# A change to a kernel

A Trainium2 kernel in raw Bass. Each change is traced through the code before it is run; then its result is given, and at the end why.

## The inputs

From the reference program:

~~~python
D_MODEL = 1024
BATCH = 1
SEQ = 512
DEPTH = 2
HEAD_DIM = 64
N_HEADS_DIL = 6
N_HEADS_DSA = 4
N_HEADS_MLA = 6
MIX_WIDTH = (N_HEADS_DIL + N_HEADS_DSA + N_HEADS_MLA) * HEAD_DIM
DILATIONS = ((128, 1), (512, 4), (2048, 16))
IDX_HEADS = 8
IDX_DIM = 64
DSA_TOPK = 256
Q_BLOCK = 128
MLA_Q_RANK = 256
MLA_KV_RANK = 128
MLA_NOPE = 64
MLA_ROPE = 32
MLA_V = 64
ROPE_THETA = 10000.0
N_BUCKETS = 32
MAX_DISTANCE = 2048
N_BIAS_HEADS = N_HEADS_DIL + N_HEADS_DSA
N_EXPERTS = 64
TOP_K = 8
EXPERT_FF = 256
SHARED_FF = 256
ROUTED_SCALE = 2.5
MOE_BLOCK = 128
DN_ALPHA = (2 * DEPTH) ** 0.25
DN_BETA = (8 * DEPTH) ** -0.25
LN_EPS = 1e-5
RMS_EPS = 1e-6
IN_SIZES = (
    N_HEADS_DIL * HEAD_DIM, N_HEADS_DIL * HEAD_DIM, N_HEADS_DIL * HEAD_DIM,
    N_HEADS_DSA * HEAD_DIM, N_HEADS_DSA * HEAD_DIM, N_HEADS_DSA * HEAD_DIM,
    IDX_HEADS * IDX_DIM, IDX_DIM, IDX_HEADS,
    MLA_Q_RANK, MLA_KV_RANK, MLA_ROPE,
)
VALUE_SEGMENTS = (2, 5)
IN_WIDTH = sum(IN_SIZES)
~~~

The reference program's inputs, by name, type and shape:

~~~text
x: float32 [1, 512, 1024]
positions: int32 [1, 512]
w_in: float32 [2, 1024, 2920]
mla_q_norm: float32 [2, 256]
mla_w_uq: float32 [2, 256, 576]
mla_kv_norm: float32 [2, 128]
mla_w_ukv: float32 [2, 128, 768]
w_out: float32 [2, 1024, 1024]
ln1_g: float32 [2, 1024]
ln1_b: float32 [2, 1024]
router_w: float32 [2, 1024, 64]
router_bias: float32 [2, 64]
exp_w1: float32 [2, 64, 1024, 256]
exp_w3: float32 [2, 64, 1024, 256]
exp_w2: float32 [2, 64, 256, 1024]
sh_w1: float32 [2, 1024, 256]
sh_w3: float32 [2, 1024, 256]
sh_w2: float32 [2, 256, 1024]
ln2_g: float32 [2, 1024]
ln2_b: float32 [2, 1024]
rel_bias: float32 [32, 10]
~~~

## The kernel

This version passes the check below. Parts that the changes do not touch are left out, as marked.

~~~python
import math
from contextlib import ExitStack
import numpy as np
import concourse.bass as bass
import concourse.mybir as mybir
from concourse.alu_op_type import AluOpType as ALU
F32 = mybir.dt.float32
I32 = mybir.dt.int32
F32R = mybir.dt.float32r
BF16 = mybir.dt.bfloat16
ACT = mybir.ActivationFunctionType
AX = mybir.AxisListType
P = 128
D, SEQ, DEPTH = 1024, 512, 2
NT = SEQ // P
KD = D // P
HD = 64
H_DIL, H_DSA, H_MLA = 6, 4, 6
# ... lines 19 to 21 left out
RQ, RKV, NOPE, ROPE = 256, 128, 64, 32
MQ = NOPE + ROPE
N_BUCKETS, MAX_DISTANCE = 32, 2048
NE, TOPK, FF, SFF = 64, 8, 256, 256
ROUTED_SCALE = 2.5
ALPHA = (2 * DEPTH) ** 0.25
# ... lines 28 to 32 left out
CAP = P
MAX_PASSES = -(-SEQ // CAP)
# ... lines 35 to 38 left out
PART = 8
# ... lines 40 to 56 left out
SPAN = P + SEQ - 1
# ... lines 58 to 96 left out
def _named(ctx, nc, names):
    return {n: ctx.enter_context(nc.semaphore(n)) for n in names.split()}
# ... lines 99 to 112 left out
def _setup(nc, d, sb):
    with ExitStack() as ctx:
        S = _named(ctx, nc, "consts_in x_in table_in positions_in bias_psum bias_row bias_row_out flip0_in flip1_in flip2_in flip3_in flip4_in mask_in bias_turned bias_out bias_stored "
                            "angle quarter sines numbers first_in")
# ... lines 117 to 128 left out
        ps = ctx.enter_context(nc.psum_tensor("ps_bias", [P, 2, 512], F32))
        ps_f = [ctx.enter_context(nc.psum_tensor(f"ps_flip{i}", [P, 512], F32)) for i in range(4)]
        half = (SPAN + 1) // 2
        x_in = d["x"].rearrange("o (t p) m -> p (o t) m", p=P)
        with nc.Block() as block:
            @block.sync
            def _(sp):
# ... lines 136 to 161 left out
            def _(pool):
                pool.sem_inc(sb["out_stored"], 16 * NT)
            @block.tensor
            def _(pe):
                pe.wait_ge(S["table_in"], 48)
                for c in range(2):
                    pe.matmul(ps[0:10, c, 0:half], raw[:], onehot[:, c * half:(c + 1) * half],
                              start=True, stop=True).then_inc(S["bias_psum"], 1)
                pe.wait_ge(S["consts_in"], 32)
                for h in range(10):
                    if h % 2 == 0:
                        pe.wait_ge(S[f"flip{h // 2}_in"], 16)
                    if h >= 4:
                        pe.wait_ge(S["bias_out"], h - 3)
                    pe.matmul(ps_f[h % 4][:], once[:, 0:P], flipped[:, h, :], start=True, stop=True
                              ).then_inc(S["bias_turned"], 1)
            @block.vector
            def _(dve):
# ... lines 180 to 186 left out
                dve.tensor_copy(sb["number"][:], once[:, P:P + CAP]).then_inc(S["numbers"], 1)
                dve.tensor_copy(sb["ones"][:], once[:, P + CAP:]).then_inc(S["numbers"], 1)
# ... lines 189 to 195 left out
                steps = 1 + NT
# ... lines 197 to 217 left out
            def _(act):
                act.wait_ge(S["quarter"], 1)
                act.activation(sb["rope"][:], ang[:], ACT.Sin).then_inc(S["sines"], 1)
                for h in range(10):
                    act.wait_ge(S["bias_turned"], h + 1)
                    act.copy(bias[:, h, :], ps_f[h % 4][:]).then_inc(S["bias_out"], 1)
# ... lines 224 to 239 left out
def _projections(nc, d, sb, l):
# ... lines 241 to 248 left out
    with ExitStack() as ctx:
        S = _named(ctx, nc, "w_in w_hi w_lo xT_lo small_in unit_made unit_out rel_used "
                            "squares mean_squares root latent_ready dve_step q_roped k_roped pool_step kr_zero rest_zero")
# ... lines 252 to 272 left out
        ps = [ctx.enter_context(nc.psum_tensor(f"pp{i}", [P, 512], F32)) for i in range(BANKS1)]
        x_sb = sb["x"]
# ... lines 275 to 281 left out
        with nc.Block() as block:
            @block.sync
            def _(sp):
                w = d["w_in"][bass.ds(l, 1)].rearrange("o (p k) c -> p (o k) c", k=KD)
                def chunk(c):
                    if c >= 2:
                        sp.wait_ge(S["w_lo"], c)
                    c0, n = CHUNKS[c]
                    sp.dma_start(wbuf[:, :, 0:n], w[:, :, c0:c0 + n]).then_inc(S["w_in"], 16)
                chunk(1)
                sp.dma_start(g_q[:], d["mla_q_norm"][bass.ds(l, 1)].rearrange("o (j p) -> p (o j)", p=P), allow_slow_non_contiguous=True).then_inc(S["small_in"], 16)
                sp.dma_start(g_kv[:], d["mla_kv_norm"][bass.ds(l, 1)].rearrange("o (j p) -> p (o j)", p=P), allow_slow_non_contiguous=True).then_inc(S["small_in"], 16)
                sp.dma_start(w_uq[:], d["mla_w_uq"][bass.ds(l, 1)].rearrange("o (j p) c -> p (o j) c", p=P)).then_inc(S["small_in"], 16)
                sp.dma_start(w_ukv[:].rearrange("p h a c -> p (h a c)"),
                             d["mla_w_ukv"][bass.ds(l, 1)].rearrange("o p c -> p (o c)")).then_inc(S["small_in"], 16)
                for c in range(2, len(CHUNKS)):
                    if c == len(CHUNKS) - 1:
                        sp.wait_ge(sb["out_stored"], (l + 1) * (16 * NT))
                    chunk(c)
            @block.tensor
            def _(pe):
                waited = set()
                for u, x in enumerate(units):
# ... lines 305 to 316 left out
                    elif kind in ("rest", "dv", "sv"):
                        t = x[-1]
                        n = CHUNKS[c][1]
                        rows = slice(t * P, (t + 1) * P)
# ... lines 321 to 328 left out
                    elif kind in ("ik", "iq", "dqk", "sqk"):
                        m = x[1] % 2 if kind != "ik" else 0
                        cols = slice(m * P, (m + 1) * P)
# ... lines 332 to 375 left out
            def halves(c):
# ... lines 377 to 383 left out
            def _(act):
# ... lines 385 to 454 left out
            def _(dve):
                steps = 0
                def step(i):
                    nonlocal steps
                    i.then_inc(S["dve_step"], 1)
                    steps += 1
                    dve.wait_ge(S["dve_step"], steps)
# ... lines 462 to 515 left out
            def _(pool):
                steps = 0
                def step(i):
                    nonlocal steps
                    i.then_inc(S["pool_step"], 1)
                    steps += 1
                    pool.wait_ge(S["pool_step"], steps)
                half = ROPE // 2
# ... lines 524 to 542 left out
def _attention(nc, d, sb, l):
    heads = ([("mla", h) for h in range(H_MLA)] + [("dil", h) for h in range(H_DIL)]
             + [("dsa", h) for h in range(H_DSA)])
    column = {"dil": 0, "dsa": H_DIL, "mla": H_DIL + H_DSA}
    units = [(kind, h, i) for kind, h in heads for i in range(NT)]
    NU = len(units)
    NS, NP, NTB = 3, 3, 2
    PADS = 4
    with ExitStack() as ctx:
        S = _named(ctx, nc, "scores_made logits_out probs_out turned probsT_out heads_made head_out "
                            "pen_added recips w_out_in bias_in pad_zero q_padded")
# ... lines 554 to 562 left out
        ps_t = [ctx.enter_context(nc.psum_tensor(f"ps_t{i}", [P, 512], F32)) for i in range(NTB)]
# ... lines 564 to 569 left out
        def q_of(kind, h, i):
            cols = slice(i * P, (i + 1) * P)
# ... lines 572 to 589 left out
        with nc.Block() as block:
            @block.sync
            def _(sp):
                sp.dma_start(bias[:], d["bias_tiles"]).then_inc(S["bias_in"], 16)
                sp.dma_start(sb["w_out"][:], d["w_out"][bass.ds(l, 1)].rearrange("o (p k) c -> p (o k) c", k=KD)
                             ).then_inc(S["w_out_in"], 16)
                sp.wait_ge(S["w_out_in"], 16)
            @block.tensor
            def _(pe):
# ... lines 599 to 633 left out
            def _(dve):
# ... lines 635 to 660 left out
            def _(act):
# ... lines 662 to 678 left out
            def _(pool):
# ... lines 680 to 704 left out
NORM_SEMS = "row_sum mean variance variance_eps deviation inverse centred"
# ... lines 706 to 711 left out
def _norm_mean(dve, S, st, t):
    dve.wait_ge(S["row_sum"], t + 1)
    dve.tensor_scalar(st[:, 1, t:t + 1], st[:, 0, t:t + 1], -1.0 / D, None, ALU.mult).then_inc(S["mean"], 1)
# ... lines 715 to 718 left out
def _norm_variance(dve, S, st, t):
    dve.wait_ge(S["variance"], t + 1)
    dve.tensor_scalar(st[:, 3, t:t + 1], st[:, 2, t:t + 1], 1.0 / D, LN_EPS, ALU.mult, ALU.add).then_inc(S["variance_eps"], 1)
def _norm_scale(dve, S, st, shift, out, t, done):
    dve.wait_ge(S["deviation"], t + 1)
    dve.reciprocal(st[:, 4, t:t + 1], st[:, 3, t:t + 1]).then_inc(S["inverse"], 1)
    dve.wait_ge(S["inverse"], t + 1)
# ... lines 726 to 735 stand in the diff
        w_out, w_out_hi, w_out_lo = sb["w_out"], sb["w_out_hi"], sb["w_out_lo"]
        r = T("r", [P, 2, D])
        junk = T("junk3", [P, D], BF16)
        st = T("st3", [P, 5, NT])
        gain, shift = T("gain1", [P, D]), T("shift1", [P, D])
        x1T = T("x1T", [P, KD, SEQ])
# ... lines 742 to 746 left out
        left, gate, place = sel, e, sel
        top8 = T("top8r", [P, NT, 8])
        gsum = T("gsum", [P, 2, NT])
        cnt = T("cnt", [P, MAX_PASSES])
        ps = lambda name, shape: ctx.enter_context(nc.psum_tensor(name, shape, F32))
# ... lines 752 to 756 left out
        ident, earlier, ones = sb["ident"][:], square[:, 0:P], square[:, P:2 * P]
        x_sb, o_sb = sb["x"], sb["o"]
        up_bank = [flat_a[:, 0:512], flat_a[:, 512:1024], ps_mix[:, 0:512], ps_mix[:, 512:1024]]
        hot, index, expert_gate = sb["hot"], sb["index"], sb["gate"]
        number, absent = sb["number"][:], sb["ones"]
        with nc.Block() as block:
            @block.sync
            def _(sp):
# ... lines 765 to 788 left out
            def _(pool):
                pool.memset(sb["rows"][:], 0.0).then_inc(S["rows_cleared"], 1)
                pool.wait_ge(S["rows_cleared"], 1)
                pool.wait_ge(S["x1_out"], 16 * NT)
                for k in range(FIRST):
                    pool.wait_ge(S["index_ready"], k + 1)
                    pool.indirect_dma_start(sb["rows"][0:CAP, k, :], None, d["x1_rows"],
                                            bass.IndirectOffsetOnAxis(ap=index[0:CAP, k, 0:1], axis=0),
                                            bounds_check=SEQ - 1, oob_is_err=False).then_inc(S[f"rows{k}_in"], 16)
                for k in range(FIRST):
                    pool.wait_ge(S[f"rows{k}_in"], 16)
            @block.tensor
            def _(pe):
# ... lines 802 to 808 left out
                def mix(t):
# ... lines 810 to 812 left out
                    for k in range(KD):
# ... lines 814 to 816 left out
                        for c in range(2):
                            out, cols = ps_mix[:, c * 512:(c + 1) * 512], slice(c * 512, (c + 1) * 512)
# ... lines 819 to 851 left out
                def pick(k):
                    pe.wait_ge(S["hot_ready"], k + 1)
                    pe.wait_ge(S["tokens"], 3)
                    if k >= 2:
                        pe.wait_ge(S["index_ready"], k - 1)
                    out = flat_x[0:CAP, (k % 2) * 512:(k % 2) * 512 + PART]
                    for t in range(NT):
                        pe.matmul(out, hot[:, k % 2, t, :], sb["parts"][:, t, k, :], start=(t == 0), stop=False)
                    pe.matmul(out, absent[:, 0:CAP], absent[:, CAP:CAP + PART], start=False, stop=True
                              ).then_inc(S["picked_made"], 1)
# ... lines 862 to 891 left out
            def _(act):
# ... lines 893 to 923 left out
            def _(dve):
                steps = 0
                def step(i):
                    nonlocal steps
                    i.then_inc(S["route_step"], 1)
                    steps += 1
                    dve.wait_ge(S["route_step"], steps)
# ... lines 931 to 993 left out
                posm = sb["posm"]
# ... lines 995 to 997 left out
                def hots(k):
                    if k >= 2:
                        dve.wait_ge(S["picked_made"], k - 1)
                    dve.tensor_tensor(hot[:, k % 2], number.unsqueeze(1).to_broadcast([P, NT, CAP]),
                                      posm[:, :, k:k + 1].to_broadcast([P, NT, CAP]), ALU.is_equal).then_inc(S["hot_ready"], 1)
                def indices(k):
                    dve.wait_ge(S["picked_made"], k + 1)
                    got = flat_x[0:CAP, (k % 2) * 512:(k % 2) * 512 + PART]
                    dve.tensor_reduce(expert_gate[0:CAP, k:k + 1], got[:, GATES:GATES + 3], AX.X, ALU.add)
                    with nc.allow_low_precision(reason="sums of two whole numbers below 2**14"):
                        dve.tensor_reduce(index[0:CAP, k, :], got[:, 0:GATES].rearrange("p (v q) -> p v q", q=2),
                                          AX.X, ALU.add).then_inc(S["index_ready"], 1)
                def gated(m):
                    dve.wait_ge(S["silu_out"], m + 1)
                    dve.wait_ge(S["up_made"], 2 * m + 2)
                    dve.tensor_tensor(act_out[:, m, :], up_bank[m + 2], act_out[:, m, :], ALU.mult).then_inc(S["gated"], 1)
# ... lines 1014 to 1017 left out
                indices(1)
                hots(3)
                gated(0)
                indices(2)
                step(dve.tensor_reduce(cnt[:, 0:1], ps_c[:, 0:NE], AX.X, ALU.max))
                step(dve.tensor_scalar(cnt[:, 1:2], cnt[:, 0:1], float(CAP), 1.0, ALU.is_gt, ALU.add))
# ... lines 1024 to 1067 stand in the diff
def _load_up(sp, d, sb, l, e, landed):
    up = _expert_weights(d)[0]
    for j in range(2):
        sp.dma_start(sb["w13"][e][:, j], up[j][bass.ds(l * NE + e, 1)].rearrange("o p k f -> p (o k) f")).then_inc(landed, 16)
def _load_down(sp, d, sb, l, e, landed):
    down = _expert_weights(d)[1]
    sp.dma_start(sb["w2"][e], down[bass.ds(l * NE + e, 1)].rearrange("o p j c -> p (o j) c")).then_inc(landed, 16)
# ... lines 1075 to 1086 stand in the diff
        w2, w2_lo = sb["w2"] + [w2_last[:]], sb["w2_lo"] + [w2_last_lo[:]]
        w13_hi = T("w13_hi", [P, 2, KD, FF], F32R)
        w2_hi = T("w2_hi", [P, 2, 2, D], F32R)
        hot, index, gate = sb["hot"], sb["index"], sb["gate"]
        rows = sb["rows"]
        chunk = sb["w_chunk"][:].rearrange("p k c -> p (k c)")
        silu = chunk[:, 0:2 * FF].rearrange("p (s c) -> p s c", s=2)
        hidden = silu
# ... lines 1095 to 1115 stand in the diff
                        sp.dma_start(w13[x.slot][:, 0], w1[e].rearrange("o p k f -> p (o k) f")).then_inc(S[f"up{x.slot}_in"], 16)
                        sp.dma_start(w13[x.slot][:, 1], w3[e].rearrange("o p k f -> p (o k) f")).then_inc(S[f"up{x.slot}_in"], 16)
                    if x.has(-SLOTS):
# ... lines 1119 to 1133 stand in the diff
                    pool.wait_ge(S["index_ready"], x.n - FIRST + 1)
                    if x.n_at_least(SLOTS):
                        pool.wait_ge(S["rows_turned"], x.n - SLOTS + 1)
                    pool.sem_inc(S["dma_turns"], 1)
                    pool.indirect_dma_start(rows[0:CAP, x.slot, :], None, d["x1_rows"],
                                            bass.IndirectOffsetOnAxis(ap=index[0:CAP, x.step, 0:1], axis=0),
                                            bounds_check=SEQ - 1, oob_is_err=False).then_inc(S[f"rows{x.slot}_in"], 16)
                def put(x):
                    pool.wait_ge(S["y_made"], x.n + 1)
                    pool.sem_inc(S["dma_turns"], 1)
                    pool.indirect_dma_start(d["y_rows"], bass.IndirectOffsetOnAxis(ap=index[0:CAP, x.step, 1:2], axis=0),
                                            y[x.slot % 2][0:CAP, :], None, bounds_check=PLACES - 1, oob_is_err=False
                                            ).then_inc(S[f"y{x.slot % 2}_out"], 16)
# ... lines 1147 to 1160 stand in the diff
                    b = x.slot % 2
                    if x.n_at_least(FIRST + 1):
                        pe.wait_ge(S["hot_ready"], x.n - FIRST)
                        pe.wait_ge(S["index_ready"], x.n - FIRST)
                    for t in range(NT):
                        mm = pe.matmul(ps_p[0:CAP, 0:PART], hot[:, b, t, :],
                                       sb["parts"][:, t, bass.ds(x.expert, 1), :].rearrange("p o v -> p (o v)"),
                                       start=(t == 0), stop=False)
                    mm = pe.matmul(ps_p[0:CAP, 0:PART], ones[:, 0:CAP], ones[:, CAP:CAP + PART], start=False, stop=True)
                    mm.then_inc(S["picked_made"], 1)
                def turn_rows(x):
                    if x.n_at_least(FIRST):
                        pe.wait_ge(S[f"rows{x.slot}_in"], 16 * (x.times(SLOTS) - (1 if x.slot < FIRST else 0)))
# ... lines 1174 to 1177 left out
                    mm.then_inc(S["rows_turned"], 1)
                def up(x, part):
# ... lines 1180 to 1193 left out
                    mm.then_inc(S["up_made" if part else "half_made"], 1)
                def turn_hidden(x):
                    b = x.slot % 2
                    pe.wait_ge(S["hidden_ready"], x.n + 1)
                    if x.has(-1):
                        pe.wait_ge(S["hidden_lo"], x.n)
# ... lines 1200 to 1202 left out
                def down(x):
                    b = x.slot % 2
                    pe.wait_ge(S["dn_lo"], x.n + 1)
                    pe.wait_ge(S["hidden_lo"], x.n + 1)
                    if x.has(-1):
                        pe.wait_ge(S["y_made"], x.n)
                    for c in range(2):
                        for j in range(2):
                            y_out, cols = ps_y[0:CAP, c * 512:(c + 1) * 512], slice(c * 512, (c + 1) * 512)
                            hi, lo = hiddenT_hi[:, b, j, :], hiddenT_lo[:, b, j, :]
                            w_hi, w_lo = w2_hi[:, b, j, cols], w2_lo[x.slot][:, j, cols]
                            pe.matmul(y_out, hi, w_hi, start=(j == 0), stop=False)
                            pe.matmul(y_out, hi, w_lo, start=False, stop=False)
                            mm = pe.matmul(y_out, lo, w_hi, start=False, stop=(j == 1))
# ... lines 1217 to 1223 stand in the diff
                    up(x, 1)
                    if x.has(1):
# ... lines 1226 to 1243 stand in the diff
                        dve.wait_ge(S[f"y{x.slot % 2}_out"], 16 * (x + -LAP).times(2))
                    dve.tensor_reduce(gate[0:CAP, x.step:x.step + 1], ps_p[0:CAP, GATES:GATES + 3], AX.X, ALU.add)
# ... lines 1246 to 1255 stand in the diff
                    dve.tensor_tensor(hidden[0:CAP, b, :], ps_up[b][0:CAP, 1, :], silu[0:CAP, b, :], ALU.mult
                                      ).then_inc(S["hidden_ready"], 1)
                def up_lo(x, half):
                    k = slice(HALF * half, HALF * half + HALF)
                    dve.wait_ge(S["up_hi_b" if half else "up_hi_a"], x.n + 1)
                    dve.tensor_tensor(w13_lo[x.slot][:, :, k, :], w13[x.slot][:, :, k, :], w13_hi[:, :, k, :].bitcast(F32),
                                      ALU.subtract).then_inc(S["up_lo_b" if half else "up_lo_a"], 1)
# ... lines 1263 to 1266 left out
                def rows_lo(x):
                    b = x.slot % 2
                    for half, k in enumerate((slice(0, HALF), slice(HALF, KD))):
                        dve.wait_ge(S["rows_hi_b" if half else "rows_hi_a"], x.n + 1)
# ... lines 1271 to 1273 left out
                def hidden_lo(x):
                    b = x.slot % 2
                    dve.wait_ge(S["hidden_hi"], x.n + 1)
                    dve.tensor_tensor(hiddenT_lo[:, b], ps_h[:, 0:2, 0:CAP], hiddenT_hi[:, b].bitcast(F32), ALU.subtract
                                      ).then_inc(S["hidden_lo"], 1)
                up_lo(Turn(0, 0), 0)
# ... lines 1280 to 1289 stand in the diff
                        up_lo(x + 1, 0)
                    hide(x)
                    if x.has(1):
# ... lines 1293 to 1299 stand in the diff
                def up_hi(x, half):
                    k = slice(HALF * half, HALF * half + HALF)
                    if not half and x.has(-SLOTS):
                        act.wait_ge(S[f"up{x.slot}_in"], 32 * (x.times(SLOTS) - 1))
                    if x.has(-1):
                        act.wait_ge(S["up_made" if half else "half_made"], x.n)
                    act.copy(w13_hi[:, :, k, :], w13[x.slot][:, :, k, :]).then_inc(S["up_hi_b" if half else "up_hi_a"], 1)
                def dn_hi(x):
                    if x.has(-EARLY_DOWN):
                        act.wait_ge(S[f"dn{x.slot}_in"], 16 * (x.times(SLOTS) - (1 if x.slot < EARLY_DOWN else 0)))
                    if x.has(-2):
                        act.wait_ge(S["down_made"], x.n - 1)
                    act.copy(w2_hi[:, x.slot % 2], w2[x.slot]).then_inc(S["dn_hi"], 1)
                def rows_hi(x):
                    b = x.slot % 2
                    act.wait_ge(S["rows_turned"], x.n + 1)
                    if x.has(-2):
                        act.wait_ge(S["up_made"], x.n - 1)
                    act.copy(rowsT_hi[:, b, 0:HALF, :], ps_t[:, 0:HALF, 0:CAP]).then_inc(S["rows_hi_a"], 1)
                    act.copy(rowsT_hi[:, b, HALF:KD, :], ps_t[:, HALF:KD, 0:CAP]).then_inc(S["rows_hi_b"], 1)
                def hidden_hi(x):
                    act.wait_ge(S["hidden_turned"], x.n + 1)
                    if x.has(-2):
                        act.wait_ge(S["down_made"], x.n - 1)
                    act.copy(hiddenT_hi[:, x.slot % 2], ps_h[:, 0:2, 0:CAP]).then_inc(S["hidden_hi"], 1)
                def gates(x):
                    act.wait_ge(S["up_made"], x.n + 1)
                    if x.has(-2):
                        act.wait_ge(S["hidden_turned"], x.n - 1)
                    act.activation(silu[0:CAP, x.slot % 2, :], ps_up[x.slot % 2][0:CAP, 0, :], ACT.Silu).then_inc(S["silu_out"], 1)
                def scaled(x):
                    act.wait_ge(S["down_made"], x.n + 1)
                    if x.n_at_least(FIRST):
                        act.wait_ge(S["index_ready"], x.n - FIRST + 1)
                    if x.has(-2):
                        act.wait_ge(S[f"y{x.slot % 2}_out"], 16 * (x.times(2) - 1))
                    act.activation(y[x.slot % 2][0:CAP, :], ps_y[0:CAP, :], ACT.Copy, scale=gate[0:CAP, x.step:x.step + 1]
                                   ).then_inc(S["y_made"], 1)
# ... lines 1338 to 1340 left out
                def step(x):
                    if x.has(1):
                        up_hi(x + 1, 0)
                    if x.has(-1):
                        hidden_hi(x + -1)
                    gates(x)
                    if x.has(1):
                        rows_hi(x + 1)
                        up_hi(x + 1, 1)
# ... lines 1350 to 1421 stand in the diff
                    _norm_squares(act, S, r[:, t % 2, :], st, junk, t)
# ... lines 1423 to 1432 stand in the diff
                        rest(t + 1)
                    dve.wait_ge(S["half_summed"], t + 1)
                    dve.wait_ge(S["summed"], t + 1)
                    dve.scalar_tensor_tensor(out=r[:, t % 2, :], in0=half[:, t % 2, :], scalar=1.0, in1=ps[t][:, :],
# ... lines 1437 to 1445 stand in the diff
        _restart(nc, S)
def trunk(nc, d, out):
    with ExitStack() as ctx:
        T = lambda name, shape, dt=F32: ctx.enter_context(nc.sbuf_tensor(name, shape, dt))
        d["x1_rows"] = nc.dram_tensor("x1_rows", [SEQ, D], F32).ap()
        d["y_rows"] = nc.dram_tensor("y_rows", [PLACES, D], F32).ap()
        d["bias_rows"] = nc.dram_tensor("bias_rows", [10, SPAN + 1], F32).ap()
        d["bias_tiles"] = nc.dram_tensor("bias_tiles", [P, 10, SEQ], F32).ap()
# ... lines 1454 to 1460 stand in the diff
        with nc.Fori(0, DEPTH) as l:
            with ExitStack() as kept:
                with ExitStack() as routed:
                    right = lambda name, shape, dt=F32: routed.enter_context(nc.sbuf_tensor(name, shape, dt, side="right"))
                    with ExitStack() as mixer:
                        M = lambda name, shape: mixer.enter_context(nc.sbuf_tensor(name, shape, F32))
# ... lines 1467 to 1471 left out
                        sb |= {"posm": right("posm", [P, NT, NE]), "hot": right("hot", [P, 2, NT, CAP], BF16),
                               "index": right("index", [P, LAP, 2], I32), "gate": right("gate", [P, LAP])}
                        right("region", [P, NT * D + KD * D])
                        at = nc.sbuf_top
                        view = lambda name, shape, dt, offset: nc.alloc_sbuf_tensor_at(name, shape, dt, offset=at + offset)
                        behind = NT * D * 4
                        sb |= {"o": view("o_sb", [P, NT, D], F32, 0), "w_out": view("w_out_sb", [P, KD, D], F32, behind)}
# ... lines 1479 to 1484 stand in the diff
                        sb["w2_next" + name] = view("w2_next" + name, w2_next, dt, 0)
                    w13 = _two_views(nc, routed, "w13", [P, 2, 2, KD, FF])
                    w2 = _two_views(nc, routed, "w2_first", [P, 2, D])
                    for name, up, down in zip(("", "_lo"), w13, w2):
                        sb["w13" + name] = [up[:, 0], up[:, 1], sb["w13_next" + name][:, 0], sb["w13_next" + name][:, 1]]
                        sb["w2" + name] = [down[:], sb["w2_next" + name][:, 0], sb["w2_next" + name][:, 1]]
# ... lines 1491 to 1501 stand in the diff
            def _(sp):
                sp.wait_ge(sb["out_stored"], 16 * NT * (DEPTH + 1))
_INS = ["x", "positions", "w_in", "mla_q_norm", "mla_w_uq", "mla_kv_norm", "mla_w_ukv", "w_out", "ln1_g", "ln1_b",
        "router_w", "router_bias", "exp_w1", "exp_w3", "exp_w2", "sh_w1", "sh_w3", "sh_w2", "ln2_g", "ln2_b", "rel_bias"]
# ... lines 1506 to 1516 left out
~~~

## The check

Each version is built for the chip and then run in the instruction-level simulator with its race detector on. The run must end, and the outputs must be finite and agree with the reference within bounds. A version can fail by a data race, a semaphore race, a deadlock, NaN or inf, wrong values, a read of memory that it has not written, or a refusal by the build. The simulator fills memory that was never written with NaN and refuses most reads of bytes that still belong to an earlier tile.

## Change 1, to the kernel above

~~~diff
--- before.py
+++ after.py
@@ -726,10 +726,12 @@
     dve.wait_ge(S["centred"], t + 1)
     dve.scalar_tensor_tensor(out=out, in0=out, scalar=st[:, 4, t:t + 1], in1=shift[:], op0=ALU.mult, op1=ALU.add
                              ).then_inc(done, 1)
+LAP = 8
+SLOTS = 4
 def _mix_and_route(nc, d, sb, l):
     with ExitStack() as ctx:
         S = _named(ctx, nc, NORM_SEMS + " norm_in small_in shared_in oT_made oT_out mixed mix_read x1_ready x1_out x1T_made x1T_out "
-                            "logits_made exps up_made silu_out gated out_hi out_lo oT_low rows_cleared scaled hot_ready picked_made index_ready "
+                            "logits_made exps up_made silu_out gated out_hi out_lo oT_low rows_cleared hot_ready picked_made index_ready "
                             "rows0_in rows1_in rows2_in ahead_in mask_ready pos_made route_step tables square_in tokens")
         T = lambda name, shape, dt=F32: ctx.enter_context(nc.sbuf_tensor(name, shape, dt))
         oT_hi, oT_lo = T("oT_hi", [P, 2, KD, P], F32R), sb["oT_lo"]
@@ -1024,44 +1026,37 @@
                 for q in range(2, MAX_PASSES):
                     step(dve.scalar_tensor_tensor(out=cnt[:, q:q + 1], in0=cnt[:, 0:1], scalar=float(q * CAP),
                                                   in1=cnt[:, q - 1:q], op0=ALU.is_gt, op1=ALU.add))
-                step(dve.tensor_copy(sb["passes"][:], cnt[:, MAX_PASSES - 1:MAX_PASSES]))
+                step(dve.tensor_scalar(cnt[:, 0:1], cnt[:, MAX_PASSES - 1:MAX_PASSES], float(NE // LAP), -float(NE // LAP), ALU.mult, ALU.add))
+                step(dve.tensor_copy(sb["laps_more"][:], cnt[:, 0:1]))
                 gated(1)
                 dve.wait_ge(S["gated"], 2)
-                dve.wait_ge(S["x1_out"], 16 * NT)
-                dve.wait_ge(S["x1T_made"], NT)
                 dve.wait_ge(S["hot_ready"], FIRST + 1)
-                for t in range(NT):
-                    o = dve.tensor_scalar(x_sb[:, t, :], x_sb[:, t, :], ALPHA, None, ALU.mult)
-                o.then_inc(S["scaled"], 1)
-                dve.wait_ge(S["scaled"], 1)
+                step(dve.tensor_scalar(posm[:, :, 0:FIRST + 1], posm[:, :, 0:FIRST + 1], float(CAP), None, ALU.subtract))
         _restart(nc, S)
-LAP = 8
-SLOTS = 4
 class Turn:
-    def __init__(self, lap, step):
-        self.lap, self.step = lap, step
+    def __init__(self, lap, step, final=False):
+        self.lap, self.step, self.final = lap, step, final
         self.n = lap * LAP + step
         self.slot = step % SLOTS
         self.known = isinstance(lap, int)
-        self.expert = self.n % NE if self.known else self.n
+        self.expert = self.n % NE
     def __add__(self, k):
         s = self.step + k
         return Turn(self.lap + s // LAP, s % LAP)
     def n_at_least(self, k):
         return not self.known or self.n >= k
     def has(self, k):
-        return not self.known or 0 <= self.n + k < NE
+        return self.n + k >= 0 if self.known else not self.final or self.step + k < LAP
     def times(self, slots):
         return self.lap * (LAP // slots) + self.step // slots + 1
-def _laps(eng, step):
+def _laps(eng, last, step):
     for s in range(LAP):
         step(Turn(0, s))
-    with eng.Fori(1, NE // LAP - 1) as lap:
+    with eng.Fori(1, last) as lap:
         for s in range(LAP):
             step(Turn(lap, s))
     for s in range(LAP):
-        step(Turn(NE // LAP - 1, s))
-LAST = Turn(NE // LAP - 1, LAP - 1)
+        step(Turn(last, s, final=True))
 def _expert_weights(d):
     up = [d[name].rearrange("l e (p k) f -> (l e) p k f", k=KD) for name in ("exp_w1", "exp_w3")]
     return up, d["exp_w2"].rearrange("l e (p j) c -> (l e) p j c", j=2)
@@ -1075,12 +1070,12 @@
 FIRST = 3
 EARLY_DOWN = 3
 EARLY = (2 * SLOTS + EARLY_DOWN) * 16
-def _experts(nc, d, sb, l):
+def _experts(nc, d, sb, l, last):
     with ExitStack() as ctx:
         S = _named(ctx, nc, "up0_in up1_in up2_in up3_in dn0_in dn1_in dn2_in dn3_in hot_ready picked_made index_ready "
                             "rows0_in rows1_in rows2_in rows3_in rows_turned rows_hi_a rows_hi_b rows_lo up_hi_a up_lo_a up_hi_b up_lo_b dn_hi dn_lo "
                             "half_made up_made silu_out hidden_ready hidden_turned "
-                            "hidden_hi hidden_lo down_made y_made y0_out y1_out shifted dma_turns ahead_in")
+                            "hidden_hi hidden_lo down_made shared_made y_made y0_out y1_out shifted dma_turns tail_in")
         T = lambda name, shape, dt=F32: ctx.enter_context(nc.sbuf_tensor(name, shape, dt))
         w2_last, w2_last_lo = _two_views(nc, ctx, "w2_last", [P, 2, D])
         w13, w13_lo = sb["w13"], sb["w13_lo"]
@@ -1095,21 +1090,22 @@
         rowsT_hi, rowsT_lo = T("rowsT_hi", [P, 2, KD, CAP], F32R), T("rowsT_lo", [P, 2, KD, CAP], F32R)
         hiddenT_hi, hiddenT_lo = T("hiddenT_hi", [P, 2, 2, CAP], F32R), T("hiddenT_lo", [P, 2, 2, CAP], F32R)
         y = [T("y", [P, D])[:], chunk[:, 2 * FF:2 * FF + D]]
-        ps = lambda name, shape: ctx.enter_context(nc.psum_tensor(name, shape, F32))
-        ps_up = [ps(f"ps_up{i}", [P, 2, FF]) for i in range(2)]
-        ps_t, ps_y = ps("ps_t", [P, KD, P]), ps("ps_y", [P, D])
-        ps_h, ps_p = ps("ps_h", [P, 4, P]), ps("ps_p", [P, 512])
+        sums = sb["ps_sum"]
+        ps_up = [sums[0][:, c * 512:(c + 1) * 512].rearrange("p (a f) -> p a f", a=2) for c in range(2)]
+        ps_t, ps_y = sums[1][:].rearrange("p (k c) -> p k c", k=KD), sums[2][:]
+        ps_h, ps_p = sums[3][:, 0:512].rearrange("p (k c) -> p k c", k=4), sums[3][:, 512:1024]
         ident = sb["ident"][:]
         ident_cap = sb["ident"][0:CAP, 0:CAP]
         number, ones = sb["number"][:], sb["ones"]
         posm = sb["posm"]
         HALF = KD // 2
+        LAST = Turn(last, LAP - 1)
         with nc.Block() as block:
             @block.sync
             def _(sp):
                 (w1, w3), w2d = _expert_weights(d)
                 def load(x):
-                    e = bass.ds(l * NE + x.n, 1)
+                    e = bass.ds(l * NE + x.expert, 1)
                     if x.has(-SLOTS):
                         sp.wait_ge(S["up_made"], x.n - SLOTS + 1)
                     if x.has(-SLOTS):
@@ -1119,15 +1115,12 @@
                         sp.wait_ge(S["down_made"], x.n - SLOTS + 1)
                     if x.has(-EARLY_DOWN):
                         sp.dma_start(w2[x.slot], w2d[e].rearrange("o p j c -> p (o j) c")).then_inc(S[f"dn{x.slot}_in"], 16)
-                _laps(sp, load)
-                sp.wait_ge(S["rows_turned"], NE)
-                for e in range(SLOTS):
-                    sp.wait_ge(S["up_made"], NE - SLOTS + e + 1)
-                    _load_up(sp, d, sb, l, e, S["ahead_in"])
-                    if e:
-                        sp.wait_ge(S["down_made"], NE - SLOTS + e)
-                        _load_down(sp, d, sb, l, e - 1, S["ahead_in"])
-                sp.wait_ge(S["ahead_in"], EARLY)
+                _laps(sp, last, load)
+                sp.wait_ge(S["rows_turned"], LAST.n + 1)
+                sp.dma_start(rows[:, 0:2], d["sh_w2"][bass.ds(l, 1)].rearrange("o (m p) c -> p (o m) c", p=P)).then_inc(S["tail_in"], 16)
+                for k, name in ((2, "ln2_g"), (3, "ln2_b")):
+                    sp.dma_start(rows[:, k, :], d[name][bass.ds(l, 1)].to_broadcast([P, D])).then_inc(S["tail_in"], 16)
+                sp.wait_ge(S["tail_in"], 48)
             @block.gpsimd
             def _(pool):
                 def gather(x):
@@ -1147,14 +1140,14 @@
                 def step(x):
                     if x.has(-2):
                         put(x + -2)
-                    gather(x + FIRST)
-                _laps(pool, step)
+                    if x.has(FIRST):
+                        gather(x + FIRST)
+                _laps(pool, last, step)
                 put(LAST + -1)
                 put(LAST)
                 for s in range(2):
-                    pool.wait_ge(S[f"y{s}_out"], 16 * (NE // 2))
-                for s in range(FIRST):
-                    pool.wait_ge(S[f"rows{s}_in"], 16 * (NE // SLOTS))
+                    pool.wait_ge(S[f"y{s}_out"], 16 * LAST.times(2))
+                    pool.sem_inc(S["dma_turns"], 1)
             @block.tensor
             def _(pe):
                 def pick(x):
@@ -1217,7 +1210,8 @@
                     mm.then_inc(S["down_made"], 1)
                 turn_rows(Turn(0, 0))
                 def step(x):
-                    pick(x + FIRST)
+                    if x.has(FIRST):
+                        pick(x + FIRST)
                     up(x, 0)
                     if x.has(-1):
                         turn_hidden(x + -1)
@@ -1226,18 +1220,36 @@
                         turn_rows(x + 1)
                     if x.has(-1):
                         down(x + -1)
-                _laps(pe, step)
+                _laps(pe, last, step)
                 turn_hidden(LAST)
                 down(LAST)
+                def shared(t):
+                    for c in range(2):
+                        cols = slice(c * 512, (c + 1) * 512)
+                        for m in range(2):
+                            mm = pe.matmul(sums[t][:, cols], sb["shared"][:, m, t * P:(t + 1) * P], rows[:, m, cols],
+                                           start=(m == 0), stop=False)
+                    return mm
+                pe.wait_ge(S["tail_in"], 48)
+                for t in (0, 1, 3):
+                    shared(t)
+                pe.wait_ge(S["y_made"], LAST.n + 1)
+                shared(2).then_inc(S["shared_made"], 1)
             @block.vector
             def _(dve):
                 def hots(x):
                     b = x.slot % 2
                     if x.n_at_least(FIRST + 2):
                         dve.wait_ge(S["picked_made"], x.n - FIRST - 1)
+                    if x.n_at_least(LAP):
+                        dve.wait_ge(S["shifted"], x.n - FIRST - 3)
                     dve.tensor_tensor(hot[:, b], number.unsqueeze(1).to_broadcast([P, NT, CAP]),
                                       posm[:, :, bass.ds(x.expert, 1)].to_broadcast([P, NT, CAP]), ALU.is_equal
                                       ).then_inc(S["hot_ready"], 1)
+                    if x.n_at_least(FIRST + 2):
+                        column = posm[:, :, bass.ds((x + -1).expert, 1)]
+                        dve.wait_ge(S["hot_ready"], x.n - FIRST - 1)
+                        dve.tensor_scalar(column, column, float(CAP), None, ALU.subtract).then_inc(S["shifted"], 1)
                 def indices(x):
                     dve.wait_ge(S["picked_made"], x.n - FIRST + 1)
                     if x.n_at_least(LAP):
@@ -1246,10 +1258,6 @@
                     with nc.allow_low_precision(reason="sums of two whole numbers below 2**14"):
                         dve.tensor_reduce(index[0:CAP, x.step, :], ps_p[0:CAP, 0:GATES].rearrange("p (v q) -> p v q", q=2),
                                           AX.X, ALU.add).then_inc(S["index_ready"], 1)
-                def next_pass():
-                    dve.wait_ge(S["hot_ready"], NE - FIRST - 1)
-                    dve.tensor_scalar(posm[:], posm[:], float(CAP), None, ALU.subtract).then_inc(S["shifted"], 1)
-                    dve.wait_ge(S["shifted"], 1)
                 def hide(x):
                     b = x.slot % 2
                     dve.wait_ge(S["silu_out"], x.n + 1)
@@ -1280,10 +1288,10 @@
                 up_lo(Turn(0, 0), 1)
                 rows_lo(Turn(0, 0))
                 def step(x):
-                    if x.known and x.n + FIRST + 1 == NE:
-                        next_pass()
-                    hots(x + (FIRST + 1))
-                    indices(x + FIRST)
+                    if x.has(FIRST + 1):
+                        hots(x + (FIRST + 1))
+                    if x.has(FIRST):
+                        indices(x + FIRST)
                     if x.has(-1):
                         hidden_lo(x + -1)
                     if x.has(1):
@@ -1293,7 +1301,7 @@
                         rows_lo(x + 1)
                         up_lo(x + 1, 1)
                     dn_lo(x)
-                _laps(dve, step)
+                _laps(dve, last, step)
                 hidden_lo(LAST)
             @block.scalar
             def _(act):
@@ -1350,72 +1358,48 @@
                     dn_hi(x)
                     if x.has(-1):
                         scaled(x + -1)
-                _laps(act, step)
+                _laps(act, last, step)
                 hidden_hi(LAST)
                 scaled(LAST)
         _restart(nc, S)
 def _second_norm(nc, d, sb, l):
     with ExitStack() as ctx:
-        S = _named(ctx, nc, NORM_SEMS + " gain2_in shift2_in shared_in first_in " + " ".join(f"y{t}a_in y{t}b_in y{t}c_in" for t in range(NT))
-                   + " paired joined half_summed summed x_ready")
+        S = _named(ctx, nc, NORM_SEMS + " first_in " + " ".join(f"y{t}a_in y{t}b_in y{t}c_in" for t in range(NT))
+                   + " half_step half_summed summed x_ready")
         QUARTER, HALF = TOPK // 4, TOPK // 2
         T = lambda name, shape: ctx.enter_context(nc.sbuf_tensor(name, shape, F32))
         got = T("got", [P, NT, TOPK, D])
-        w2 = T("sh_w2_sb", [P, 2, D])
         half = T("half_sum", [P, 2, D])
         r = T("r5", [P, 2, D])
         junk = T("junk5", [P, D])
         st = T("st5", [P, 5, NT])
-        gain, shift = T("gain2", [P, D]), T("shift2", [P, D])
-        ps = [ctx.enter_context(nc.psum_tensor(f"ps_sum{i}", [P, D], F32)) for i in range(NT)]
+        gain, shift = sb["rows"][:, 2, :], sb["rows"][:, 3, :]
+        ps = sb["ps_sum"]
         ident = sb["ident"][:]
         x = sb["x"]
         with nc.Block() as block:
             @block.sync
             def _(sp):
                 y = d["y_rows"].rearrange("(t p s) c -> t p s c", p=P, s=TOPK)
-                sp.dma_start(w2[:], d["sh_w2"][bass.ds(l, 1)].rearrange("o (m p) c -> p (o m) c", p=P)).then_inc(S["shared_in"], 16)
                 for t in range(NT):
                     sp.dma_start(got[:, t, HALF:TOPK], y[t, :, HALF:TOPK]).then_inc(S[f"y{t}a_in"], 16)
                     sp.dma_start(got[:, t, 0:QUARTER], y[t, :, 0:QUARTER]).then_inc(S[f"y{t}b_in"], 16)
                     sp.dma_start(got[:, t, QUARTER:HALF], y[t, :, QUARTER:HALF]).then_inc(S[f"y{t}c_in"], 16)
-                    if t < 2:
-                        tile, name = ((gain, "ln2_g"), (shift, "ln2_b"))[t]
-                        sp.dma_start(tile[:], d[name][bass.ds(l, 1)].to_broadcast([P, D])).then_inc(S[("gain2_in", "shift2_in")[t]], 16)
                 _load_first_chunk(sp, d, sb, (DEPTH - 1) - l, S["first_in"])
                 for t in range(NT):
                     sp.wait_ge(S["x_ready"], t + 1)
                     sp.dma_start(d["out"][:, t * P:(t + 1) * P, :].rearrange("o p m -> p (o m)"), x[:, t, :]).then_inc(sb["out_stored"], 16)
                 sp.wait_ge(S["first_in"], 16)
-            @block.gpsimd
-            def _(pool):
-                for t in range(NT):
-                    pool.wait_ge(S[f"y{t}a_in"], 16)
-                    pool.tensor_tensor(got[:, t, TOPK - 2, :], got[:, t, TOPK - 2, :], got[:, t, TOPK - 1, :], ALU.add).then_inc(S["paired"], 1)
-                    pool.wait_ge(S["paired"], t + 1)
-                    pool.tensor_tensor(got[:, t, TOPK - 2, :], got[:, t, TOPK - 2, :], x[:, t, :], ALU.add).then_inc(S["joined"], 1)
-                    pool.wait_ge(S["joined"], t + 1)
             @block.tensor
             def _(pe):
                 halves = [slice(0, 512), slice(512, 1024)]
-                def shared(t):
-                    for cols in halves:
-                        for m in range(2):
-                            pe.matmul(ps[t][:, cols], sb["shared"][:, m, t * P:(t + 1) * P], w2[:, m, cols], start=(m == 0), stop=False)
-                def places(t):
-                    for part, slots in (("b", range(QUARTER)), ("c", range(QUARTER, HALF))):
+                for t in range(NT):
+                    for part, slots in (("a", (HALF,)), ("b", range(QUARTER)), ("c", range(QUARTER, HALF))):
                         pe.wait_ge(S[f"y{t}{part}_in"], 16)
                         for cols in halves:
                             for s in slots:
                                 mm = pe.matmul(ps[t][:, cols], ident, got[:, t, s, cols], start=False, stop=(s == HALF - 1))
                     mm.then_inc(S["summed"], 1)
-                pe.wait_ge(S["shared_in"], 16)
-                shared(0)
-                shared(1)
-                for t in range(NT):
-                    places(t)
-                    if t + 2 < NT:
-                        shared(t + 2)
             @block.scalar
             def _(act):
                 for t in range(NT):
@@ -1423,10 +1407,18 @@
                     _norm_deviation(act, S, st, t)
             @block.vector
             def _(dve):
+                steps = 0
                 def rest(t):
-                    dve.wait_ge(S["joined"], t + 1)
-                    dve.tensor_reduce(half[:, t % 2, :], got[:, t, HALF:TOPK - 1, :].rearrange("p s c -> p c s"), AX.X, ALU.add
-                                      ).then_inc(S["half_summed"], 1)
+                    nonlocal steps
+                    out = half[:, t % 2, :]
+                    dve.wait_ge(S[f"y{t}a_in"], 16)
+                    dve.tensor_tensor(out, got[:, t, HALF + 1, :], got[:, t, HALF + 2, :], ALU.add).then_inc(S["half_step"], 1)
+                    dve.wait_ge(S["half_step"], steps + 1)
+                    dve.tensor_tensor(out, out, got[:, t, HALF + 3, :], ALU.add).then_inc(S["half_step"], 1)
+                    dve.wait_ge(S["half_step"], steps + 2)
+                    steps += 2
+                    dve.scalar_tensor_tensor(out=out, in0=x[:, t, :], scalar=ALPHA, in1=out, op0=ALU.mult, op1=ALU.add
+                                             ).then_inc(S["half_summed"], 1)
                 rest(0)
                 for t in range(NT):
                     if t + 1 < NT:
@@ -1437,9 +1429,6 @@
                                              op0=ALU.mult, op1=ALU.add, accum_out=st[:, 0, t:t + 1]
                                              ).then_inc(S["row_sum"], 1)
                     _norm_mean(dve, S, st, t)
-                    if t == 0:
-                        dve.wait_ge(S["gain2_in"], 16)
-                        dve.wait_ge(S["shift2_in"], 16)
                     _norm_centre(dve, S, r[:, t % 2, :], st, gain, x[:, t, :], t)
                     _norm_variance(dve, S, st, t)
                     _norm_scale(dve, S, st, shift, x[:, t, :], t, S["x_ready"])
@@ -1454,7 +1443,7 @@
         sb = {"x": T("x_sb", [P, NT, D]),
               "mask": T("mask", [P, SEQ]), "ident": T("ident", [P, P]), "w_chunk": T("w_chunk", [P, KD, CHUNK_FIRST]),
               "row": T("row", [P, PLACE_AT + NT]), "rope": T("rope", [P, NT, 2, ROPE // 2]),
-              "number": T("number", [P, CAP], BF16), "ones": T("ones", [P, CAP + PART], BF16), "passes": T("passes", [P, 1], I32)}
+              "number": T("number", [P, CAP], BF16), "ones": T("ones", [P, CAP + PART], BF16), "laps_more": T("laps_more", [P, 1], I32)}
         sb["out_stored"] = ctx.enter_context(nc.semaphore("out_stored"))
         d["out"] = out
         _setup(nc, d, sb)
@@ -1479,6 +1468,7 @@
                         w2_next, w13_next = [P, 2, 2, D], [P, 2, 2, KD, FF]
                         _attention(nc, d, sb, l)
                     sb["shared"] = kept.enter_context(nc.sbuf_tensor("shared", [P, 2, SEQ], F32))
+                    sb["rows"] = kept.enter_context(nc.sbuf_tensor("rows", [P, SLOTS, D], F32))
                     sb["parts"] = routed.enter_context(nc.sbuf_tensor("parts", [P, NT, NE, PART], BF16))
                     for name, dt in (("", F32), ("_lo", F32R)):
                         sb["w13_next" + name] = view("w13_next" + name, w13_next, dt, behind)
@@ -1491,11 +1481,14 @@
                     sb["w_out_lo"] = view("w_out_lo", [P, KD, D], F32R, behind)
                     sb["w_out_hi"] = w13[1][:].rearrange("p s a k f -> p (s a k f)").rearrange("p (k c) -> p k c", k=KD)
                     sb["oT_lo"] = w2[1][:].rearrange("p j (k c) -> p (j k) c", c=P).rearrange("p (s k) c -> p s k c", s=2)
-                    sb["rows"] = routed.enter_context(nc.sbuf_tensor("rows", [P, SLOTS, D], F32))
                     _mix_and_route(nc, d, sb, l)
-                    passes = nc.values_load(sb["passes"][0:1, 0:1], min_val=1, max_val=MAX_PASSES)
-                    with nc.Fori(0, passes) as _:
-                        _experts(nc, d, sb, l)
+                    more = nc.values_load(sb["laps_more"][0:1, 0:1], min_val=0, max_val=(MAX_PASSES - 1) * (NE // LAP))
+                    more_laps = nc.alloc_registers("more_laps")
+                    nc.regs_alu(more_laps, more, 0, op=ALU.max)
+                    more = nc.snap(more_laps, min_val=0, max_val=(MAX_PASSES - 1) * (NE // LAP))
+                    last = nc.snap(more + (NE // LAP - 1))
+                    sb["ps_sum"] = [kept.enter_context(nc.psum_tensor(f"ps_sum{t}", [P, D], F32)) for t in range(NT)]
+                    _experts(nc, d, sb, l, last)
                 _second_norm(nc, d, sb, l)
         with nc.Block() as block:
             @block.sync
~~~

### Trace

1. Hunks in order.
 - `LAP`, `SLOTS` move up; the `scaled` semaphore goes.
 - Mix tail: `laps_more` replaces `passes`, the ALPHA scaling of `x_sb` goes, `posm[:, :, 0:4]` gets `- CAP`.
 - `Turn` gains `final`, `% NE` and a new `has`; `_laps` takes `last`.
 - `_experts`: PSUM becomes views of `ps_sum`; `load` uses `x.expert`; the reload tail becomes three DMAs into `rows`; gather, pick, hots and indices are guarded; PE adds `shared`; DVE shifts one `posm` column per turn.
 - `_second_norm`: the weight, gain and shift tiles and the Pool block go; slot 4 moves to PE, slots 5 to 7 and ALPHA*x to DVE.
 - `trunk`: `rows` and `ps_sum` are in `kept`; `last` comes from a register.

2. Lap count. `cnt[:, 3]` holds passes 1 to 4 (`MAX_PASSES` = 512/128 = 4). `mult 8, add -8` gives 0, 8, 16, 24, matching `max_val` 24. `cnt[:, 0:1]` is overwritten through `step`, whose wait precedes the I32 copy. `last` is 7 to 31, so n ends at 63 to 255. `Fori(1, last)` covers laps 1 to 6 at one pass, then the final lap 7. No lap is lost or doubled.

3. `Turn`. Does `x + k` losing `final` do harm? Positive-k guards (`has(1)`, `has(FIRST)`, `has(FIRST + 1)`) are called in the printed lines on the step's own x, which has `final`. Helpers receiving x+1 or x-1 test negative k, and an unknown lap gives true, right because its n is at least 7. Final step 4: `has(3)` is 7 < 8, true; step 5 false. So gather, pick and indices end at LAST; hots ends at final step 3, also LAST. `Turn(0,7)+1` is `Turn(1,0)`, still known, n = 8. Closed.

4. Column shifts. Mix makes hots 0..3, and `wait_ge(S["hot_ready"], FIRST + 1)` precedes the subtraction on columns 0..3. In `_experts`, hots(4) raises `hot_ready` to 1 without a shift; hots(5) waits 5-4 = 1, then shifts column 4. In general hots(n) sets `hot_ready` to n-3, and waiting for n-4 proves hots(n-1) has read column n-1 before it is rewritten. Turn 64 reads column 0, shifted once in mix; hots(65) shifts it again for turn 128. Column 63 is shifted by hots(64). Each column gets one CAP per pass.

5. Is the RAW wait strong enough? Before hots(n), n-5 shifts have been issued; the wait asks n-6, so the newest, column n-2, may be in flight. hots(n) reads column n. Turn 68 needs the shift of column 4, count 1, and waits 62. At n = 8 the wait is 2 with 3 issued, so it cannot block. The WAW on a column is 64 turns apart and covered by the same wait. Closed by `dve.wait_ge(S["shifted"], x.n - FIRST - 3)`.

6. Do the counts carry past turn 63 without a restart? Turn 64 in slot 0: `times(4)` = 8*2+0+1 = 17. Rows: first gather in mix, so 16 here, wait 256. Up: first load ahead, wait 32*16. Down slot 0 is likewise 16; slot 3 loads at n = 3, so slot 3 at n = 67 waits 16*17. `load(64)` waits `up_made` 61 and `down_made` 61, proving turn 60 finished with slot 0, and reads expert 0 of layer l. `indices(64)` waits y0 for turn 56: `times(2)` = 7*4+1 = 29, and turn 56 is the 29th even turn. Removing the tail reload therefore leaves no unmatched count.

7. Pool end: `LAST.times(2)` = 4*last+4, half of 8*(last+1) turns, so both y streams are drained. Every gathered row is waited for by `turn_rows`, so dropping the `rows{s}_in` waits leaves no loose DMA. The two `sem_inc`s on `dma_turns` meet no printed wait.

8. Tail loads. `rows_turned` at LAST.n+1 means PE has read every gathered slot, and each gather had landed before. `sh_w2` fills slots 0,1 as [P,2,1024]; gain and shift fill 2,3. PE waits for the full 48, the sum of three DMAs, and SP waits too, so no partial count is used.

9. PSUM. Four [P,1024] F32 tensors are 4*2 = 8 banks, exactly the capacity. Mix has left its context by then, and `_second_norm` allocates none. The views give ps_up banks 0 and 1, ps_t 2-3, ps_y 4-5, ps_h 6, ps_p 7, so no two old tensors share a bank.

10. Can `shared` overwrite a bank still being read? Banks 0,1: `down(LAST)` waits `hidden_lo` LAST.n+1, which follows hidden_hi, hidden_turned, hidden_ready and silu_out; both readers are finished. Banks 2,3: the last up depends on both row splits through the row buffers; its wait is in left-out lines. Bank 6: the same hidden_lo wait covers both of its readers. Bank 7: indices(LAST) raised `index_ready`, which gather(LAST) awaited, whose `rows_in` PE awaited in `turn_rows(LAST)`. Banks 4,5: `pe.wait_ge(S["y_made"], LAST.n + 1)` stands before `shared(2)`. Closed.

11. Accumulation. Per bank, m = 0 starts with `start=True`, then m = 1 adds. The Trainium skill's PSUM page says a start clears bits over the whole bank; each `cols` is its own bank and nothing later starts there. In `_second_norm`, slots 4, 0, 1, 2, 3 all add with `start=False`; stop comes at slot 3. Both operands of `shared` are F32 in SBUF, K = 128, N = 512, legal.

12. Sum. PE: shared plus slots 0..4. DVE: 5+6, +7, then ALPHA*x. All eight slots and the residual appear once. `x1` is no longer scaled in mix, so ALPHA is applied once. `half_step` waits at t = 0 are 1, 2; at t = 1 they are 3, 4; at t = 3, 7, 8. `half[:, t % 2]` is reused after `_norm_mean` has waited `row_sum` of its reader. x[t] is read by rest(t), and `half_summed` is awaited before the norm overwrites x[t]. The removed Pool block's `paired` and `joined` have no remaining printed waiter.

13. Removed mix waits `x1_out` and `x1T_made` protected the overwrite of `x_sb`, which is gone; Pool still waits for `x1_out` before gathering.

14. Space. `rows` (16 KiB) moves from `routed` to `kept`, so mix and experts keep their totals. `_second_norm` gains 16 KiB and loses w2 (8) plus gain and shift (8): net zero. Left-side order stays nested: shared, rows, then `parts` and the rest of `routed`.

15. Deadlock. SP's tail needs only `rows_turned`; PE's tail needs SP and ACT; ACT's scaled(LAST) needs down_made and an earlier y put, which Pool issues after the earlier y_made. No cycle.

16. The riskiest access is `shared` writing banks lately read by ACT and DVE, closed by the hidden_lo chain and the `y_made` wait. What remains is builder handling of `% NE` on a register value and of the `regs_alu` clamp, which the code does not settle. The forecast is a pass.

Verdict before the run: it passes the check (chance of passing: 82 in 100).

### Result

The version passed the check. It also gave the right result on a Trainium2 chip.

## Why change 1 passed

A near version read memory that it had not written, or went out of bounds:

~~~text
RuntimeError: Attempt to read data for psum tensor ps_sum0 (id: 32) accessed memory that's potentially conflicting with
  - ps_up0 (line 1093, 
~~~

From that version to this one:

~~~diff
--- before.py
+++ after.py
@@ -1091,8 +1091,8 @@
         hiddenT_hi, hiddenT_lo = T("hiddenT_hi", [P, 2, 2, CAP], F32R), T("hiddenT_lo", [P, 2, 2, CAP], F32R)
         y = [T("y", [P, D])[:], chunk[:, 2 * FF:2 * FF + D]]
-        ps = lambda name, shape: ctx.enter_context(nc.psum_tensor(name, shape, F32))
-        ps_up = [ps(f"ps_up{i}", [P, 2, FF]) for i in range(2)]
-        ps_t, ps_y = ps("ps_t", [P, KD, P]), ps("ps_y", [P, D])
-        ps_h, ps_p = ps("ps_h", [P, 4, P]), ps("ps_p", [P, 512])
+        sums = sb["ps_sum"]
+        ps_up = [sums[0][:, c * 512:(c + 1) * 512].rearrange("p (a f) -> p a f", a=2) for c in range(2)]
+        ps_t, ps_y = sums[1][:].rearrange("p (k c) -> p k c", k=KD), sums[2][:]
+        ps_h, ps_p = sums[3][:, 0:512].rearrange("p (k c) -> p k c", k=4), sums[3][:, 512:1024]
         ident = sb["ident"][:]
         ident_cap = sb["ident"][0:CAP, 0:CAP]
@@ -1224,16 +1224,16 @@
                 turn_hidden(LAST)
                 down(LAST)
-                def shared(t, left, right):
-                    for out, cols in ((left, slice(0, 512)), (right, slice(512, 1024))):
+                def shared(t):
+                    for c in range(2):
+                        cols = slice(c * 512, (c + 1) * 512)
                         for m in range(2):
-                            mm = pe.matmul(out, sb["shared"][:, m, t * P:(t + 1) * P], rows[:, m, cols], start=(m == 0), stop=False)
+                            mm = pe.matmul(sums[t][:, cols], sb["shared"][:, m, t * P:(t + 1) * P], rows[:, m, cols],
+                                           start=(m == 0), stop=False)
                     return mm
-                flat_t = ps_t[:].rearrange("p k c -> p (k c)")
                 pe.wait_ge(S["tail_in"], 48)
-                shared(0, *(q[:].rearrange("p a f -> p (a f)") for q in ps_up))
-                shared(1, flat_t[:, 0:512], flat_t[:, 512:1024])
-                shared(3, ps_h[:].rearrange("p k c -> p (k c)"), ps_p[:, :])
+                for t in (0, 1, 3):
+                    shared(t)
                 pe.wait_ge(S["y_made"], LAST.n + 1)
-                shared(2, ps_y[:, 0:512], ps_y[:, 512:1024]).then_inc(S["shared_made"], 1)
+                shared(2).then_inc(S["shared_made"], 1)
             @block.vector
             def _(dve):
@@ -1375,5 +1375,5 @@
         st = T("st5", [P, 5, NT])
         gain, shift = sb["rows"][:, 2, :], sb["rows"][:, 3, :]
-        ps = [ctx.enter_context(nc.psum_tensor(f"ps_sum{i}", [P, D], F32)) for i in range(NT)]
+        ps = sb["ps_sum"]
         ident = sb["ident"][:]
         x = sb["x"]
@@ -1488,4 +1488,5 @@
                     more = nc.snap(more_laps, min_val=0, max_val=(MAX_PASSES - 1) * (NE // LAP))
                     last = nc.snap(more + (NE // LAP - 1))
+                    sb["ps_sum"] = [kept.enter_context(nc.psum_tensor(f"ps_sum{t}", [P, D], F32)) for t in range(NT)]
                     _experts(nc, d, sb, l, last)
                 _second_norm(nc, d, sb, l)
~~~

The version depends on sums that cross a block boundary. `_experts` leaves the shared expert's product in PSUM, and `_second_norm` adds to it with `start=False` and then reads `ps[t]`.

This holds because `sb["ps_sum"]` is allocated once in `kept`. `shared(t)` writes `sums[t]` with `start=(m == 0)`, and `ps = sb["ps_sum"]` names the same tensors. The four tensors take 8 banks, and the expert tensors are bank-aligned views of them.

The near version wrote the products through `ps_up`, `ps_t`, `ps_h`, `ps_p` and `ps_y`, then allocated fresh `ps_sum{i}` tensors in `_second_norm` and never started them. The message says a read for `ps_sum0` met memory still belonging to `ps_up0`. The reader is likely the first `start=False` matmul on `ps[0]` or the DVE read of it; the message does not say. The deciding rule comes from the check above and the message: the simulator refuses most reads, under a new tensor, of bytes that still belong to an earlier one. The PSUM page says data and bits stay in physical PSUM, so this is ownership in the simulator; no chip run of the near version is shown.

Overwriting the expert values is also ordered: `pe.wait_ge(S["y_made"], LAST.n + 1)` precedes `shared(2)`, and `down(LAST)` waits for `hidden_lo`.

The trace in hindsight. The forecast was right. Steps 9 and 11 decide it: views of one set of tensors, no new allocation in `_second_norm`, started by `shared` and continued with `start=False`. The trace never says that ownership by tensor is what matters, and step 16 names bank reuse as the riskiest access instead. Recounted: n ends at 63 to 255, `hots(68)` waits 62, turn 64 waits 256 for its rows, y0 is 29 at turn 56, and the last `half_step` waits are 7 and 8. Step 10 rests on left-out waits for banks 2 and 3. The pass settles, for the runs made, step 16's doubt over `% NE` and the `regs_alu` clamp. The chip's right result agrees.

To carry over. When a PSUM partial sum is started in one block and continued with `start=False` in another, check that both blocks name the same live tensor, not just the same banks. Then check that every reader of the scratch views is done before the sum starts there.
